# A change to a kernel

A Trainium2 kernel in raw Bass. Each change is traced through the code before it is run; then its result is given, and at the end why.

## The inputs

From the reference program:

~~~python
D_MODEL = 1024
BATCH = 1
SEQ = 512
DEPTH = 1
MIX_WIDTH = D_MODEL
ATT_WIDTH = MIX_WIDTH // 2
GMLP_WIDTH = MIX_WIDTH - ATT_WIDTH
ATT_HEAD_DIM = 64
N_ATT_HEADS = ATT_WIDTH // ATT_HEAD_DIM
N_GMLP_GROUPS = 8
GMLP_GROUP_DIM = GMLP_WIDTH // N_GMLP_GROUPS
CHUNK = 128
Q_BLOCK = 128
D_FF = 2816
CONV_WIDTH = 3
EPS = 1e-6
Q_END = ATT_WIDTH
K_END = 2 * ATT_WIDTH
V_END = 3 * ATT_WIDTH
U_END = V_END + GMLP_WIDTH
G_END = U_END + GMLP_WIDTH
IN_COLS = G_END + N_ATT_HEADS
CHUNK_2 = 64
LEFT_CHUNKS = 8
BAND = (LEFT_CHUNKS + 1) * CHUNK_2
MLA_HEADS = 8
MLA_Q_RANK = 256
MLA_KV_RANK = 128
MLA_NOPE = 64
MLA_ROPE = 32
MLA_QK = MLA_NOPE + MLA_ROPE
MLA_V = 64
ROPE_THETA = 10000.0
CA_HEADS = 8
CA_HEAD_DIM = 64
REL_CLIP = 128
D_MIX = MLA_HEADS * MLA_V + CA_HEADS * CA_HEAD_DIM
D_IN = MLA_Q_RANK + MLA_KV_RANK + MLA_ROPE + 3 * CA_HEADS * CA_HEAD_DIM
N_MOD = 6
NEG_INF = -1e30
_drawn_inputs = setup_inputs
def setup_inputs(seed=0):
    out = dict(first_inputs(seed))
    for name, value in second_inputs(seed + 1).items():
        if name != "x":
            out[name + "_2"] = value
    return out
def setup_inputs(seed=0):
    import zlib
    import numpy as np
    out = dict(_drawn_inputs(seed))
    spreads = {}
    factors = {'norm_mix_g': 3.442,
     'gmlp_norm_g': 8.0,
     'norm_ffn_g': 4.451,
     'conv_b': 8.0,
     'g_attn_norm_2': 6.946,
     'g_q_latent_2': 8.0,
     'g_kv_latent_2': 5.34,
     'g_mla_q_2': 8.0,
     'g_mla_k_2': 8.0,
     'g_ca_q_2': 8.0,
     'g_ca_k_2': 8.0,
     'conv_b_2': 17.98,
     'g_mlp_norm_2': 6.337}
    for name, (base, spread) in spreads.items():
        noise = np.random.default_rng([zlib.crc32(name.encode()), seed]).standard_normal(out[name].shape)
        drawn = base * np.exp(spread * noise) if base else spread * noise
        out[name] = __import__('jax').numpy.asarray(drawn.astype(out[name].dtype))
    for name, factor in factors.items():
        out[name] = (out[name] * factor).astype(out[name].dtype)
    return out
~~~

## The kernel

This version passes the check below. Parts that the changes do not touch are left out, as marked.

~~~python
from contextlib import ExitStack
import numpy as np
import concourse.bass as bass
from concourse import mybir
ALU = mybir.AluOpType
ACT = mybir.ActivationFunctionType
F32 = mybir.dt.float32
F32R = mybir.dt.float32r
BF16 = mybir.dt.bfloat16
I32 = mybir.dt.int32
AX_X = mybir.AxisListType.X
P = 128
D = 1024
T = 512
KD = D // P
# ... lines 16 to 19 left out
FF = 2816
KF = FF // P
UP_TILES = 2 * KF
EPS = 1e-6
MLA_QK = 96
ROPE = 32
# ... lines 26 to 34 left out
H = T // 2
# ... lines 36 to 67 left out
def build(nc, xT, cols_in, stream1, down1, stream2, down2, ada, c_row, w_spatial_T, b_spatial_rows, positions, rel_rows, outT):
    ctx = ExitStack()
    with ctx:
# ... lines 71 to 74 left out
        psum = ctx.enter_context(nc.psum_tensor("psum", [P, 8, 512], F32))
        bank = [psum[:, b, :] for b in range(8)]
        SS_BANKS = bank[2:4]
        SS_FINAL = bank[6]
        def half(j):
            return slice(H * j, H * j + H)
        cols = sb("cols", [P, n_cols])
        mod_sum = sb("mod_sum", [P, 2, N_ADA])
        mod = sb("mod", [P, 6, KD])
# ... lines 84 to 89 left out
        final_w = sb("final_w", [P, KD])
        sb("to_row", [P, ROW_PAD])
        h = sb("h", [P, KD, T])
        xh = sb("xh", [P, KD, T], F32R)
        xl = sb("xl", [P, KD, T], F32R)
# ... lines 95 to 98 left out
        scratch = [sb(f"scratch{s}", [P, T]) for s in range(4)]
        ss_acc = sb("ss_acc", [P, T])
        ss_final = sb("ss_final", [P, T])
# ... lines 102 to 109 left out
        with ExitStack() as s:
            acth = sb("acth", [P, KF, T], F32R, s)
            actl = sb("actl", [P, KF, T], F32R, s)
# ... lines 113 to 178 left out
        rel_high, rel_low = sem("rel_high"), sem("rel_low")
        out_done = sem("out_done")
        setup1, setup2 = sem("setup1"), sem("setup2")
        c_landed, csil_done, csil_moved = sem("c_landed"), sem("csil_done"), sem("csil_moved")
        class Stage:
# ... lines 184 to 191 stand in the diff
            s = Stage()
            s.mm, s.h = sems(name, "mm", "h")
            return s
        def up_stage(name, w, b):
            s = Stage()
# ... lines 197 to 203 stand in the diff
        p1 = Stage()
        p1.mm, p1.act, p1.dve = sems("p1", "mm", "act", "dve")
        p2 = Stage()
        p2.mm, p2.dve = sems("p2", "mm", "dve")
        forget = Stage()
        forget.act, forget.dve = sems("forget", "act", "dve")
        decay = Stage()
        decay.hi, decay.dve, decay.head = sems("decay", "hi", "dve", "head")
        gate = Stage()
        gate.sq, gate.sum, gate.rstd, gate.done = sems("gate", "sq", "sum", "rstd", "done")
        mixing = Stage()
        mixing.mm, mixing.bias, mixing.done = sems("mixing", "mm", "bias", "done")
        att = Stage()
        att.qk, att.max, att.exp, att.rinv, att.norm, att.pt, att.ptc, att.pv = sems("att", "qk", "max", "exp", "rinv", "norm", "pt", "ptc", "pv")
        heads = Stage()
        heads.hi, heads.lo = sems("heads", "hi", "lo")
        mix = Stage()
        mix.hi, mix.lo = sems("mix", "hi", "lo")
# ... lines 222 to 225 left out
        rope.dve, rope.sq = sems("rope", "dve", "sq")
        head = Stage()
        head.sq, head.ss, head.root, head.rstd, head.pre, head.done = sems("head", "sq", "ss", "root", "rstd", "pre", "done")
        lat = Stage()
        lat.hi, lat.lo = sems("lat", "hi", "lo")
# ... lines 231 to 257 left out
        OUT_BANKS = bank[3:7]
        PIECES = [(KD - 2, 0, OUT_BANKS[2]), (KD - 1, 0, OUT_BANKS[3]), (KD - 2, 1, OUT_BANKS[0]), (KD - 1, 1, OUT_BANKS[1])]
        WHOLE = KD - 2
        DOWN_PIECES = [bank[5], bank[7]]
# ... lines 262 to 269 left out
        def head_tiles(a, p):
            if a == 0:
                return oh[:, p, :], ol[:, p, :]
            k = (None, 4, 0)[a] + p
            return xh[:, k, :], xl[:, k, :]
# ... lines 275 to 282 stand in the diff
        @block.sync
        def _(sp):
            def chunk(source, j, n, slot, width, first=False):
                if not first:
                    sp.wait_ge(lo_done, n - 1)
                sp.dma_start(raw[slot][:, 0:width], source[bass.ds(j * P, P), :]).then_inc(landed[slot], 16)
            def ada_tile(a, b, first=False):
                if not first:
                    sp.wait_ge(ada_red, (a - 1) * 2)
                sp.dma_start(ada_raw[:, b, :], ada[bass.ds(a * P, P), :]).then_inc(ada_landed[b], 16)
            def stream(source, base, j0, count, with_ada=None):
                with sp.Fori(0, count // 2) as i:
# ... lines 295 to 298 left out
            for j in range(2):
                sp.dma_start(h[:, :, half(j)], xT[:, half(j)].rearrange("(k p) t -> p k t", p=P)).then_inc(x_landed[j], 16)
                chunk(stream1, j, j, j, CHUNK, first=True)
# ... lines 302 to 304 left out
            for b in range(2):
                ada_tile(b, b, first=True)
# ... lines 307 to 319 left out
            stream(stream1, 0, BASE1["up"] + 2, KF - 2, ada_up)
# ... lines 321 to 327 left out
            stream(stream2, base, BASE2["up"] - base, KF)
# ... lines 329 to 334 left out
        def _(pool):
            def low(n, slot, w=CHUNK):
                pool.wait_ge(hi_done, n + 1)
                pool.tensor_tensor(wl[slot][:, 0:w], raw[slot][:, 0:w], wh[slot][:, 0:w].bitcast(F32), ALU.subtract).then_inc(lo_done, 1)
# ... lines 339 to 369 left out
            pool.tensor_tensor(wl[0][:, 0:w], raw[0][:, 0:w], wh[0][:, 0:w].bitcast(F32), ALU.subtract).then_inc(lo_first, 1)
            pool.wait_ge(hi_done, 1)
            pool.tensor_tensor(wl[0][:, w:], raw[0][:, w:], wh[0][:, w:].bitcast(F32), ALU.subtract).then_inc(lo_done, 1)
# ... lines 373 to 382 left out
            pool.wait_ge(res_down1.h, KD + 1)
# ... lines 384 to 407 left out
            def rel_parts(hd):
# ... lines 409 to 414 left out
                pool.tensor_tensor(low[:, :], source[:, :], high[:, :].bitcast(F32), ALU.subtract).then_inc(rel_low, 1)
# ... lines 416 to 426 left out
        def _(act):
            def high(n, slot, i16=None):
                w = chunk_width(n)
                if i16 is None:
                    act.wait_ge(landed[slot], 16 * (n // 2 + 1))
                    act.activation(wh[slot][:, 0:w], raw[slot][:, 0:w], ACT.Copy).then_inc(hi_done, 1)
                else:
                    act.wait_ge(landed[slot], i16 + 16 * (n // 2 + 1))
                    act.activation(wh[slot][:, 0:w], raw[slot][:, 0:w], ACT.Copy).then_inc(hi_done, 1)
            def split_next(n, used, value, i=None, per=2):
                if n + 2 >= N_CHUNKS:
                    return
                act.wait_ge(used, value)
                high(n + 2, n % 2, None if i is None else i * (16 * per // 2))
            def split_quarter(n, x, used, value):
                m, w = n + 2, CHUNK // 4
                if x == 0:
                    act.wait_ge(used, value)
                    act.wait_ge(landed[m % 2], 16 * (m // 2 + 1))
                ins = act.activation(wh[m % 2][:, w * x:w * x + w], raw[m % 2][:, w * x:w * x + w], ACT.Copy)
                if x == 3:
                    ins.then_inc(hi_done, 1)
            def quarters(n, used, value):
                return {KD + x: lambda x=x: split_quarter(n, x, used, value) for x in range(4)}
# ... lines 451 to 464 stand in the diff
                    if x in aside:
                        aside[x]()
                    if x == KD - 1:
# ... lines 468 to 476 stand in the diff
            def attend(a, prob, probT, neg_max, row_sum, col0, beside=None, before=None):
                def turned(step):
                    V, w = unit(a, step - TURN_LAG), width(step - TURN_LAG)
                    act.wait_ge(att.pt, V + 1)
                    if V >= 2:
                        act.wait_ge(att.pv, V - 1)
                    act.activation(probT[V % 2][:, :, 0:w], TURN_BANKS[:, :, 0:w], ACT.Copy).then_inc(att.ptc, 1)
                for step in range(STEPS + LAG):
# ... lines 485 to 489 left out
                    if step < STEPS:
# ... lines 491 to 493 left out
                        for e in range(2):
                            c = col0 + 2 * step + e
                            act.wait_ge(att.max, 2 * V + e + 1)
                            act.activation(prob[V % 4][:, e, 0:w], scores_banks(a, V)[e][:, 0:w], ACT.Exp, bias=neg_max[:, c:c + 1],
                                           scale=1.0, accum_out=row_sum[:, c:c + 1]).then_inc(att.exp, 1)
                    if beside is not None:
                        beside(step)
                    if turning and a == 0:
                        turned(step)
                    if step > TB + LAG - 1 and (step - LAG) % TB == 0:
                        heads_high(a, (step - LAG) // TB - 1)
                heads_high(a, PAIRS - 1)
            def piece(res, norm, x):
                m, j, _ = PIECES[x]
                square(norm, m, res.h, WHOLE + x + 1, WHOLE + x + 1, half(j))
            def residual_out(res, norm, base):
                for c in range(KD // 2):
                    if c < KD // 2 - 1:
                        for m in (2 * c, 2 * c + 1):
                            square(norm, m, res.h, m + 1, m + 1)
                        split_next(base + c, res.mm, 2 * c + 2)
                piece(res, norm, 0)
# ... lines 516 to 518 left out
            def after_out(res, norm, base):
                return {3: lambda: piece(res, norm, 3)} | quarters(base + KD // 2 - 1, res.mm, WHOLE + len(PIECES))
            def residual_down(res, norm, base, asides=()):
                def tile(m, base, i=None):
                    for e in range(2):
                        split_next(base + e, res.mm, m * 2 + (e + 1), i)
                    if norm is not None:
                        square(norm, m, res.h, m + 1, m + 1)
                tile(0, base)
                tile(1, base + 2)
                for m, aside in enumerate(asides):
                    aside()
                    tile(2 + m, base + 2 * (2 + m))
                m0 = 2 + len(asides)
                with act.Fori(0, KD - 1 - m0) as i:
                    tile(i + m0, base + 2 * m0, i)
                if norm is not None:
                    split_next(base + 2 * KD - 2, res.mm, 2 * KD - 1)
# ... lines 537 to 543 stand in the diff
                                       scale=col(L.w, i * 12 + (3 * r + 2))).then_inc(L.base, 1)
                    start(0)
                    split_next(base, L.mm, i * 4 + 2, i_landed)
# ... lines 547 to 561 stand in the diff
            act.wait_ge(setup1, 5)
            def input_squares(j):
                act.wait_ge(x_landed[j], 16)
                for k in range(KD):
                    n = KD * j + k
                    if k >= 4:
                        act.wait_ge(norm_mix.acc, n - 2)
                    act.activation(sq_room(n), h[:, k, half(j)], ACT.Square).then_inc(norm_mix.sq, 1)
# ... lines 570 to 572 left out
            act.activation(wh[0][:, 0:w], raw[0][:, 0:w], ACT.Copy).then_inc(hi_first, 1)
            act.activation(wh[0][:, w:], raw[0][:, w:], ACT.Copy).then_inc(hi_done, 1)
            norm_rsqrt(norm_mix, 0, eps_c)
            norm_high(norm_mix, eps_c, None, {3: lambda: input_squares(1), KD - 2: lambda: high(1, 1)})
            act.wait_ge(c_landed, 16)
            act.activation(csil[:, :], c_raw, ACT.Exp, scale=-1.0).then_inc(csil_done, 1)
            act.wait_ge(csil_done, 1)
            act.activation(csil[:, :], csil[:, :], ACT.Ln, bias=ones[:, 0:1]).then_inc(csil_done, 1)
            act.wait_ge(csil_done, 2)
            act.activation(csil[:, :], csil[:, :], ACT.Exp, scale=-1.0).then_inc(csil_done, 1)
# ... lines 583 to 598 left out
            rsqrt(vrs[:, :], vsum[:, :], HD, eps_c, gate.rstd, 0)
            act.wait_ge(forget.dve, 1)
            act.activation(lf[0][:, :], bank[4][:, :], ACT.Abs, bias=col("b_forget")).then_inc(forget.act, 1)
            act.wait_ge(forget.act, 1)
            act.activation(lf[0][:, :], lf[0][:, :], ACT.Exp, scale=-1.0).then_inc(forget.act, 1)
            act.wait_ge(forget.act, 2)
            act.activation(lf[0][:, :], lf[0][:, :], ACT.Ln, bias=ones[:, 0:1]).then_inc(forget.act, 1)
            act.wait_ge(forget.dve, 4)
            act.activation(dec_q[:, :], dec_all[:, :], ACT.Copy).then_inc(decay.hi, 1)
            split_next(5, p1.mm, P1["v0"])
            split_next(6, p1.mm, P1["v"][3])
            def queries(p):
                act.wait_ge(p1.mm, P1["q"][p])
                act.activation(q1[:, p, :], (bank[0] if p == 0 else NEXT_BANK)[:, :], ACT.Copy, scale=HD ** -0.5).then_inc(p1.act, 1)
# ... lines 613 to 618 left out
            def beside(step):
# ... lines 620 to 623 left out
                if 0 <= t < 4:
                    act.wait_ge(p1.mm, P1["k"][PAIRS - 1])
                    act.wait_ge(mixing.done, t + 1)
                    act.activation(xh[:, 4 + t, :], scratch[t][:, :], ACT.Copy).then_inc(mix.hi, 1)
            attend(0, prob1, probT1, neg_max1, row_sum1, 0, beside, next_queries)
            residual_out(res_out1, norm_ffn, BASE1["out"])
            norm_high(norm_ffn, eps_c, None, after_out(res_out1, norm_ffn, BASE1["out"]))
            up(up1, BASE1["up"])
            def cosines():
# ... lines 633 to 635 left out
                act.activation(q_trig[64:96, :], turn[64:96, :], ACT.Sin, bias=halfpi_c[64:96, :], scale=-1.0).then_inc(trig.act, 1)
                act.activation(k_trig[0:64, :], turn[0:64, :], ACT.Sin, bias=halfpi_c[0:64, :], scale=-1.0).then_inc(trig.act, 1)
# ... lines 638 to 643 left out
            residual_down(res_down1, norm_final, BASE1["down"], (cosines, sines))
            def load_rel(hd):
                if hd >= 2:
                    act.wait_ge(rel_low, hd - 1)
                src = bass.AP(rel_rows.tensor, hd * REL_LEN, [[1, P], [1, T - 64]])
                act.dma_start(rel[hd % 2][:, 0:T - 64], src).then_inc(rel_landed[hd % 2], 16)
                src = bass.AP(rel_rows.tensor, hd * REL_LEN + T - 64, [[1, 64], [1, 64]])
                act.dma_start(rel[hd % 2][0:64, T - 64:T], src).then_inc(rel_landed[hd % 2], 16)
            norm_rsqrt(norm_attn2, 0, eps2_c)
            def last_half():
                square(norm_final, KD - 1, res_down1.h, KD + 1, KD, half(1))
            norm_high(norm_attn2, eps2_c, 0, {3: last_half} | quarters(N1 + N_DOWN - 1, res_down1.mm, 2 * KD + 1))
            act.wait_ge(res_down1.h, KD + 1)
            load_rel(0)
            load_rel(1)
            act.wait_ge(norm_final.ss, 1)
            rsqrt(ss_acc[:, :], SS_FINAL[:, :], D, eps_c, norm_final.rstd, 0)
            base = N1 + N_DOWN
            def head_square(out, tile, mm):
                act.wait_ge(p2.mm, mm)
                act.activation(out, tile, ACT.Square).then_inc(head.sq, 1)
            def head_root(job, width, ss_bank, times=1):
# ... lines 666 to 668 left out
                r = scratch[job % 4]
                act.activation(r[:, :], ss_bank[:, :], ACT.Ln, bias=(eps_c if times == 1 else eps64_c)[:, :],
                               scale=float(times * times) / width).then_inc(head.root, 1)
                act.wait_ge(head.root, job + 1)
                act.activation(r[:, :], r[:, :], ACT.Exp, scale=-0.5).then_inc(head.rstd, 1)
            split_next(base, p2.mm, P2["rope"])
            head_square(sq2[0][:, :], bank[0][:, :], P2["kv"])
            for b in range(2):
                act.activation(sqk[b][64:P, :], bank[1][64:P, :], ACT.Square).then_inc(rope.sq, 1)
            split_next(base + 1, p2.mm, P2["ql"][1])
            head_square(sq2[1][:, :], bank[2][:, :], P2["ql"][0])
            act.wait_ge(norm_attn2.lo, 2 * KD)
            head_square(scratch[3][:, :], bank[3][:, :], P2["ql"][1])
# ... lines 682 to 684 left out
            act.activation(kvh[:, :], scratch[0][:, :], ACT.Copy).then_inc(lat.hi, 1)
            for t in range(2):
                act.wait_ge(head.pre, 2 + t)
                act.activation(qlh[:, t, :], scratch[2 + t][:, :], ACT.Copy).then_inc(lat.hi, 1)
            act.wait_ge(lat.lo, 3)
            for p in range(PAIRS + 1):
# ... lines 691 to 697 left out
                if p:
                    for which in range(2):
                        x = job_c(p - 1, which)
                        head_root(x, HD, SS_BANKS[which], 1 if which else 8)
# ... lines 702 to 729 left out
            residual_out(res_out2, norm_mlp2, BASE2["out"])
            norm_high(norm_mlp2, eps_c, 3, after_out(res_out2, norm_mlp2, BASE2["out"]))
# ... lines 732 to 734 left out
        def _(dve):
            def ada_sum(a):
                dve.wait_ge(ada_landed[a % 2], 16 * (a // 2 + 1))
                if a == ADA_EARLY:
                    dve.wait_ge(csil_moved, 2)
                for e in range(2):
                    c = csil[:, T * e:T * e + T] if a < ADA_EARLY else CSIL_HALVES[e][:, :]
                    part = ada_raw[:, a % 2, T * e:T * e + T]
                    dve.tensor_tensor_reduce(part, part, c, 1.0, 0.0, ALU.mult, ALU.add, mod_sum[:, e, a:a + 1]).then_inc(ada_red, 1)
            def zero(norm, acc):
                dve.memset(acc[:, :], 0.0).then_inc(norm.acc, 1)
# ... lines 746 to 752 stand in the diff
                        aside()
                    if x < 2 * KD:
                        j, k = x // KD, x % KD
                        if k == 0:
# ... lines 757 to 771 stand in the diff
                    dve.tensor_tensor(h[:, m, tokens], h[:, m, tokens], b[:, tokens], ALU.add).then_inc(res.h, 1)
                else:
                    dve.scalar_tensor_tensor(h[:, m, tokens], b[:, tokens], mod[:, gain, bass.ds(m, 1)], h[:, m, tokens], ALU.mult, ALU.add).then_inc(res.h, 1)
            def piece(res, norm, gain, x):
                m, j, b = PIECES[x]
                add_residual(res, m, b, WHOLE + x + 1, gain, half(j))
                add_square(norm, ss_acc, WHOLE + x, half(j))
            def residual_out(res, norm, gain, ada_too):
                zero(norm, ss_acc)
                for m in range(WHOLE):
                    if ada_too and m in (0, 4):
                        ada_sum(m // 2 + 2)
                        ada_sum(m // 2 + 3)
                    if ada_too and m == 4:
                        for e in range(2):
                            dve.tensor_copy(CSIL_HALVES[e][:, :], csil[:, T * e:T * e + T]).then_inc(csil_moved, 1)
                    add_residual(res, m, (FIRST_OUT[m] if m < 2 else OUT_BANKS[m % 4]), m + 1, gain)
                    add_square(norm, ss_acc, m)
                for x in range(len(PIECES) - 1):
                    piece(res, norm, gain, x)
            def residual_down(res, gain):
                with dve.Fori(0, KD // 2) as i:
                    for r in range(2):
                        add_residual(res, i * 2 + r, bank[4 + r], i * 4 + (2 * r + 2), gain)
# ... lines 796 to 802 stand in the diff
                zero(norm, ss_final)
                dve.memset(ss_acc[:, :], 0.0).then_inc(weighted_acc, 1)
                def tiles(m0, i, count=2):
                    for r in range(count):
                        m = i * 2 + (m0 + r)
                        add_residual(res, m, bank[4 + (m0 + r) % 2], i * 4 + (2 * m0 + 2 * r + 2), None)
                        add_weighted(m, m, norm)
                tiles(0, 0, 1)
                early()
                tiles(1, 0, 1)
                with dve.Fori(0, KD // 2 - 2) as i:
                    tiles(2, i)
                late()
                tiles(KD - 2, 0, 1)
                last_half(res, norm, 0)
            def last_half(res, norm, j):
                add_residual(res, KD - 1, DOWN_PIECES[j], 2 * KD + j, None, half(j))
                add_weighted(KD - 1 + j, KD - 1, norm, half(j))
            def up(L, ada_too):
                def four_tiles(i, ada_tiles):
                    def conv(r):
                        for tap in (1, 0):
                            d = 2 - tap
                            if tap == 1:
                                dve.wait_ge(L.base, i * 4 + (r + 1))
                            else:
                                dve.wait_ge(L.tap, i * 4 + (r + 1))
                            dve.scalar_tensor_tensor(scratch[r][:, d:T], bank[r][:, 0:T - d], col(L.w, i * 12 + (3 * r + tap)),
                                                     scratch[r][:, d:T], ALU.mult, ALU.add).then_inc(L.tap if tap else L.conv, 1)
# ... lines 832 to 841 stand in the diff
                    conv(1)
                    for x in ada_tiles[2:4]:
                        ada_sum(x)
                    conv(2)
                    gated(2)
                    conv(3)
                    gated(3)
                    low(2)
                    low(3)
                if ada_too:
                    for i in range(KF // 2):
                        four_tiles(i, range(ADA_EARLY + 4 * i, min(ADA_EARLY + 4 * i + 4, N_ADA)))
                else:
                    with dve.Fori(0, KF // 2) as i:
                        four_tiles(i, ())
            def heads_low(a, p):
                high, low = head_tiles(a, p)
                dve.wait_ge(heads.hi, PAIRS * a + p + 1)
                dve.tensor_tensor(low, HEADS_BANKS[p % 2][:, :], high.bitcast(F32), ALU.subtract).then_inc(heads.lo, 1)
            def attend(a, prob, neg_max, row_sum, col0, before=None, beside=None):
                for step in range(STEPS + LAG):
# ... lines 863 to 876 left out
                    if NORM_LAG <= step < STEPS + NORM_LAG:
# ... lines 878 to 882 left out
                        dve.tensor_scalar(prob[V % 4][:, 0, 0:w], prob[V % 4][:, 0, 0:w], row_sum[:, c:c + 1], None, ALU.mult).then_inc(att.norm, 1)
                        dve.tensor_scalar(prob[V % 4][:, 1, 0:w], prob[V % 4][:, 1, 0:w], row_sum[:, c + 1:c + 2], None, ALU.mult).then_inc(att.norm, 1)
# ... lines 885 to 887 left out
            def mix_low(e0, count, tile0, source):
                for e in range(count):
                    dve.wait_ge(mix.hi, e0 + e + 1)
                    dve.tensor_tensor(xl[:, tile0 + e, :], source(e)[:, :], xh[:, tile0 + e, :].bitcast(F32), ALU.subtract).then_inc(mix.lo, 1)
            zero(norm_mix, ss_acc)
            def input_sums(j):
                for n in range(KD * j, KD * j + KD):
                    dve.wait_ge(norm_mix.acc, n + 1)
                    dve.wait_ge(norm_mix.sq, n + 1)
                    dve.tensor_tensor(ss_acc[:, half(j)], ss_acc[:, half(j)], sq_room(n), ALU.add).then_inc(norm_mix.acc, 1)
# ... lines 898 to 901 left out
            dve.tensor_tensor(csil[:, :], csil[:, :], c_raw, ALU.mult).then_inc(csil_done, 1)
# ... lines 903 to 905 left out
            for t in range(TB):
                dve.wait_ge(p1.act, 3 + t)
                dve.tensor_tensor(scratch[2 + t % 2][:, :], vg[:, t, :], vg[:, t, :], ALU.mult).then_inc(gate.sq, 1)
                dve.wait_ge(gate.sq, t + 1)
                dve.tensor_reduce(vsum[:, HEADS * t:HEADS * t + HEADS], scratch[2 + t % 2][:, :].rearrange("p (g d) -> p g d", g=HEADS),
                                  AX_X, ALU.add).then_inc(gate.sum, 1)
            dve.wait_ge(p1.mm, P1["f"])
            dve.tensor_scalar(lf[1][:, :], bank[4][:, :], col("b_forget"), 0.0, ALU.add, ALU.min).then_inc(forget.dve, 1)
            dve.memset(scratch[0][:, :], 1.0).then_inc(forget.dve, 1)
            dve.wait_ge(forget.act, 3)
            dve.wait_ge(forget.dve, 2)
            dve.tensor_tensor(lf[1][:, :], lf[1][:, :], lf[0][:, :], ALU.subtract).then_inc(forget.dve, 1)
            dve.wait_ge(forget.dve, 3)
            dve.tensor_tensor_scan(dec_all[:, :], scratch[0][:, :], lf[1][:, :], 0.0, ALU.mult, ALU.add).then_inc(forget.dve, 1)
            dve.wait_ge(decay.hi, 1)
            dve.tensor_tensor(lf[0][:, :], dec_all[:, :], dec_q[:, :].bitcast(F32), ALU.subtract).then_inc(decay.dve, 1)
            dve.wait_ge(decay.dve, 1)
            dve.tensor_scalar(dec_all[0:32, :], dec_q[0:32, :].bitcast(F32), -1.0, None, ALU.mult).then_inc(decay.dve, 1)
            dve.tensor_scalar(dec_all[32:64, :], lf[0][32:64, :], -1.0, None, ALU.mult).then_inc(decay.dve, 1)
# ... lines 925 to 927 left out
            dve.tensor_scalar(dec_q[0:64, :], dec_all[0:64, :], 0.0, 1.0, ALU.mult, ALU.add).then_inc(decay.dve, 1)
            dve.wait_ge(decay.dve, 6)
            dve.wait_ge(gate.rstd, 2)
            for t in range(TB):
                groups = vg[:, t, :].rearrange("p (g d) -> p g d", g=HEADS)
                dve.tensor_tensor(groups, groups,
                                  vrs[:, HEADS * t:HEADS * t + HEADS].rearrange("p (g c) -> p g c", c=1).broadcast_to([P, HEADS, HD]),
                                  ALU.mult).then_inc(gate.done, 1)
# ... lines 936 to 939 left out
            for t in range(4):
                dve.wait_ge(mixing.mm, t + 1)
                dve.scalar_tensor_tensor(scratch[t][:, :].rearrange("p (n i) -> p n i", n=TB), MIX_BANKS[t][:, :].rearrange("p (n i) -> p n i", n=TB),
                                         col("gmlp_g", t), bsp[:, t:t + 1, :].broadcast_to([P, TB, P]), ALU.mult, ALU.add).then_inc(mixing.bias, 1)
                dve.wait_ge(mixing.bias, t + 1)
                dve.tensor_tensor(scratch[t][:, :], scratch[t][:, :], u_sb[:, t, :], ALU.mult).then_inc(mixing.done, 1)
# ... lines 946 to 949 left out
            def decay_head(hd):
                if hd < HEADS:
                    dve.tensor_scalar(dec_k[hd % 4][:, :], dec_all[:, :], col("head_row", hd), None, ALU.mult).then_inc(decay.head, 1)
# ... lines 953 to 958 left out
            def beside(step):
# ... lines 960 to 962 left out
                if 0 <= t < 4:
                    mix_low(t, 1, 4 + t, lambda e: scratch[t])
            attend(0, prob1, neg_max1, row_sum1, 0, next_keys, beside)
            residual_out(res_out1, norm_ffn, None, True)
            norm_tiles(norm_ffn, lambda k: col("ffn_g", k), None, lambda: piece(res_out1, norm_ffn, None, 3))
# ... lines 968 to 970 left out
            dve.tensor_tensor(mod[:, :, :], mod_sum[:, 0, :].rearrange("p (j k) -> p j k", j=6),
                              cols[:, a:a + 6 * KD].rearrange("p (j k) -> p j k", j=6), ALU.add).then_inc(mod_done, 1)
            dve.wait_ge(mod_done, 1)
            dve.tensor_tensor(mod[:, :, :], mod[:, :, :], mod_sum[:, 1, :].rearrange("p (j k) -> p j k", j=6), ALU.add).then_inc(mod_done, 1)
            dve.wait_ge(mod_done, 2)
            for j, g in enumerate(("attn2_g", "mlp2_g")):
                a = COLS[g][0]
                dve.scalar_tensor_tensor(modA[:, j, :], mod[:, 3 * j + 1, :], 1.0, cols[:, a:a + KD], ALU.add, ALU.mult).then_inc(mod_done, 1)
            a = COLS["final_g"][0]
            gains = cols[:, a:a + KD]
            dve.tensor_tensor(final_w[:, :], gains, gains, ALU.mult).then_inc(mod_done, 1)
            dve.wait_ge(mod_done, 5)
            dve.tensor_scalar(final_w[:, :], final_w[:, :], EPS, None, ALU.add).then_inc(mod_done, 1)
            dve.tensor_tensor(modA[:, 0, :], modA[:, 0, :], gains, ALU.mult).then_inc(mod_done, 1)
# ... lines 985 to 988 left out
            def angles():
                dve.wait_ge(pos_landed, 16)
                steps = [
                    lambda: dve.tensor_copy(ang, pos_i),
                    lambda: dve.tensor_scalar(ang, ang, col("inv_freq"), None, ALU.mult),
                    lambda: dve.tensor_scalar(turn, ang, float(0.5 / np.pi), TURNS, ALU.mult, ALU.add),
                    lambda: dve.tensor_scalar(turn, turn, -TURNS, None, ALU.add),
                    lambda: dve.scalar_tensor_tensor(ang, turn, -C1, ang, ALU.mult, ALU.add),
                    lambda: dve.scalar_tensor_tensor(ang, turn, -C2, ang, ALU.mult, ALU.add),
                    lambda: dve.scalar_tensor_tensor(ang, turn, -C3, ang, ALU.mult, ALU.add),
# ... lines 999 to 1003 left out
                dve.memset(q_trig[0:64, :], 1.0).then_inc(trig.dve, 1)
            def trig_rows():
                dve.wait_ge(trig.act, 5)
                dve.wait_ge(trig.dve, 9)
                dve.tensor_scalar(q_trig, q_trig, col("mq_g"), col("q_sign"), ALU.mult, ALU.mult).then_inc(trig.row, 1)
                dve.tensor_scalar(k_trig, k_trig, col("mkr_g"), col("k_sign"), ALU.mult, ALU.mult).then_inc(trig.row, 1)
            residual_down_final(res_down1, norm_final, angles, trig_rows)
            norm_tiles(norm_attn2, lambda k: modA[:, 0, k:k + 1], lambda k: mod[:, 0, k:k + 1], lambda: last_half(res_down1, norm_final, 1))
            dve.wait_ge(trig.row, 2)
            dve.wait_ge(rope.sq, 2)
            dve.tensor_tensor(k_rope[64:P, :], bank[1][64:P, :], k_trig[64:P, :], ALU.mult).then_inc(rope.dve, 1)
            dve.tensor_tensor(turn[64:P, :], bank[1][0:64, :], k_trig[0:64, :], ALU.mult).then_inc(rope.dve, 1)
            dve.wait_ge(rope.dve, 2)
            dve.tensor_tensor(k_rope[64:P, :], k_rope[64:P, :], turn[64:P, :], ALU.add).then_inc(rope.dve, 1)
            def head_rstd(job):
                dve.wait_ge(head.rstd, job + 1)
                return scratch[job % 4]
            r = head_rstd(JOB_KV)
            dve.scalar_tensor_tensor(r[:, :], bank[0][:, :], col("kvl_g"), r[:, :], ALU.mult, ALU.mult).then_inc(head.pre, 1)
            r = head_rstd(JOB_QL)
            for t in range(2):
                dve.scalar_tensor_tensor(scratch[2 + t][:, :], bank[2 + t][:, :], col("ql_g", t), r[:, :], ALU.mult, ALU.mult).then_inc(head.pre, 1)
            dve.wait_ge(lat.hi, 1)
            dve.tensor_tensor(kvl[:, :], scratch[0][:, :], kvh[:, :].bitcast(F32), ALU.subtract).then_inc(lat.lo, 1)
            for t in range(2):
                dve.wait_ge(lat.hi, 2 + t)
                dve.tensor_tensor(qll[:, t, :], scratch[2 + t][:, :], qlh[:, t, :].bitcast(F32), ALU.subtract).then_inc(lat.lo, 1)
            dve.wait_ge(norm_final.rstd, 2)
            for k in range(KD):
                dve.scalar_tensor_tensor(h[:, k, :], h[:, k, :], col("final_g", k), ss_acc[:, :], ALU.mult, ALU.mult).then_inc(norm_final.tmp, 1)
            for p in range(PAIRS):
                for which, (out, g) in enumerate(((cq, "cq_g"), (ck, "ck_g"))):
                    r = head_rstd(job_c(p, which))
                    dve.scalar_tensor_tensor(out[:, p, :], bank[c_bank(p) + which][:, :], col(g), r[:, :], ALU.mult, ALU.mult).then_inc(head.done, 1)
# ... lines 1038 to 1044 left out
            for hd in range(HEADS):
# ... lines 1046 to 1050 left out
                dve.tensor_tensor(mq[:, hd, :], tile[:, :], q_trig, ALU.mult).then_inc(head.pre, 1)
                dve.wait_ge(head.pre, 4 + 2 * hd)
                dve.tensor_tensor(mq[:, hd, :], mq[:, hd, :], r[:, :], ALU.mult).then_inc(head.done, 1)
                tile = bank[m_bank(hd) + 1]
                r = head_rstd(job_m(hd, 1))
                dve.scalar_tensor_tensor(mk[0:64, hd, :], tile[0:64, :], col_at("mk_g", 0, 64), r[0:64, :], ALU.mult, ALU.mult).then_inc(head.pre, 1)
                dve.tensor_tensor(mk[64:P, hd, :], k_rope[64:P, :], r[64:P, :], ALU.mult).then_inc(head.done, 1)
            attend(2, prob2, neg_max2, row_sum2, 2 * STEPS)
            dve.wait_ge(norm_final.tmp, KD)
            residual_out(res_out2, norm_mlp2, 2, False)
            norm_tiles(norm_mlp2, lambda k: modA[:, 1, k:k + 1], lambda k: mod[:, 3, k:k + 1], lambda: piece(res_out2, norm_mlp2, 2, 3))
# ... lines 1062 to 1064 left out
        def _(pe):
            def split_product(out, lhs, rhs, first, last):
                for n, (a, b) in enumerate(((0, 0), (0, 1), (1, 0))):
                    ins = pe.matmul(out, lhs[a], rhs[b], start=first and n == 0, stop=last and n == 2)
# ... lines 1069 to 1078 left out
            def normed_pair(banks, slot, mm, norm, aside):
                for j in range(2):
                    for k in range(KD):
                        if j == 0 and k == 3:
                            aside()
                        pe.wait_ge(norm.lo, KD * j + k + 1)
# ... lines 1085 to 1101 left out
            def norm_sum(norm, j, acc, count):
                pe.wait_ge(acc, count)
                pe.matmul(SS_BANKS[j][:, half(j)], ones[:, :], ss_acc[:, half(j)], start=True, stop=True).then_inc(norm.ss, 1)
            def attend(a, ready, scores, bias, v, prob, probT, ident, beside=None):
                for step in range(STEPS + LAG):
                    if step < STEPS:
# ... lines 1108 to 1116 left out
                        for e in range(2):
                            bias(p, i, e, outs[e], w).then_inc(att.qk, 1)
# ... lines 1119 to 1129 left out
                    if step >= LAG:
                        V, p, i = unit(a, step - LAG), (step - LAG) // TB, (step - LAG) % TB
                        pe.wait_ge(att.ptc, V + 1)
                        if p >= 2 and i == 0:
                            pe.wait_ge(heads.lo, PAIRS * a + p - 1)
# ... lines 1135 to 1150 left out
            def out_begins(base, a, step):
                if step < STEPS:
                    return
                if step == STEPS:
                    pe.wait_ge(lo_done, base + 1)
                    if a == 0:
                        pe.wait_ge(mix.lo, 4)
                    else:
                        pe.wait_ge(heads.lo, PAIRS * a)
                    pe.wait_ge(att.exp, 2 * unit(a, STEPS - 1))
                first_out(base, a, PAIRS + step - STEPS)
            def residual_out(res, norm, base, a):
                for k in range(PAIRS):
                    pe.wait_ge(heads.lo, PAIRS * a + k + 1)
# ... lines 1165 to 1178 left out
                for x, (m, j, b) in enumerate(PIECES):
                    pe.wait_ge(res.h, WHOLE - 3 + x)
                    if x == 3:
                        norm_sum(norm, 0, norm.acc, WHOLE + 3)
                    features_tile(b, n % 2, m % 2, half(j), inputs).then_inc(res.mm, 1)
            def residual_down(L, res, base, norm):
                def two_tiles(i, first=False):
                    m0, c0 = (0, base) if first else (2, base + 4)
                    for r in range(2):
                        for e in range(2):
# ... lines 1189 to 1192 left out
                            for kk in range(KF // 2):
                                k = KF // 2 * e + kk
                                if first and r == 0:
                                    pe.wait_ge(L.lo, k + 1)
# ... lines 1197 to 1207 left out
                for m, j, e in ((KD - 2, None, 0), (KD - 2, None, 1), (KD - 1, 1, 0), (KD - 1, 0, 0), (KD - 1, 0, 1), (KD - 1, 1, 1)):
# ... lines 1209 to 1212 left out
                    out, tokens = (bank[4], slice(0, T)) if j is None else (DOWN_PIECES[j], half(j))
# ... lines 1214 to 1223 left out
            def up(L, norm, base):
                def chunks(count, i, first=False):
                    c0 = 0 if first else 2
                    for c in range(count):
                        pe.wait_ge(lo_done, i * count + (base + c0 + c + 1))
                        for e in range(2):
                            r = 2 * (c % 2) + e
                            m = c0 // 2 + c // 2
                            if not first:
                                pe.wait_ge(L.conv, i * (2 * count) + (4 * m + r - 3))
# ... lines 1234 to 1445 left out
def kernel(**inputs):
# ... lines 1447 to 1500 left out
    half = ROPE // 2
# ... lines 1502 to 1504 left out
    scale = f32(MLA_QK ** -0.5)
# ... lines 1506 to 1532 left out
~~~

## The check

Each version is built for the chip and then run in the instruction-level simulator with its race detector on. The run must end, and the outputs must be finite and agree with the reference within bounds. A version can fail by a data race, a semaphore race, a deadlock, NaN or inf, wrong values, a read of memory that it has not written, or a refusal by the build. The simulator fills memory that was never written with NaN and refuses most reads of bytes that still belong to an earlier tile.

## Change 1, to the kernel above

~~~diff
--- before.py
+++ after.py
@@ -184,8 +184,9 @@
             pass
         def sems(stage, *names):
             return [sem(f"{stage}_{x}") for x in names]
-        def norm_stage(name):
+        def norm_stage(name, tile_banks=(5, 6)):
             s = Stage()
+            s.tiles = tile_banks
             s.sq, s.acc, s.ss, s.rstd, s.tmp, s.hi, s.lo = sems(name, "sq", "acc", "ss", "rstd", "tmp", "hi", "lo")
             return s
         def residual_stage(name):
@@ -197,7 +198,8 @@
             s.w, s.b = w, b
             s.mm, s.base, s.tap, s.conv, s.silu, s.gated, s.hi, s.lo = sems(name, "mm", "base", "tap", "conv", "silu", "gated", "hi", "lo")
             return s
-        norm_mix, norm_ffn, norm_final, norm_attn2, norm_mlp2 = [norm_stage(x) for x in ("nmix", "nffn", "nfin", "natt", "nmlp")]
+        norm_mix, norm_ffn, norm_final, norm_attn2, norm_mlp2 = [
+            norm_stage(*x) for x in (("nmix", (6, 7)), ("nffn",), ("nfin",), ("natt", (4, 5)), ("nmlp",))]
         mod_done = sem("mod_done")
         res_out1, res_down1, res_out2, res_down2 = [residual_stage(x) for x in ("ro1", "rd1", "ro2", "rd2")]
         up1, up2 = up_stage("up1", "conv_w", "conv_b"), up_stage("up2", "conv_w2", "conv_b2")
@@ -275,8 +277,12 @@
         CSIL_HALVES = [ss_final, bank[7]]
         c_raw = k1[:, 0:D // T, :].rearrange("p k t -> p (k t)")
         q1_room = [q1[:, b, 0:H] for b in range(4)]
-        def norm_tile(x):
-            return scratch[2 + x % 2][:, half(x // 2 % 2)]
+        SQUARES = bank[0]
+        GATES = bank[5:7]
+        def norm_tile(norm, x):
+            return bank[norm.tiles[x % 2]][:, half(x // 2 % 2)]
+        def rstd(j):
+            return SS_BANKS[j][:, half(j)]
         def sq_room(n):
             return scratch[n // 2 % 2][:, half(n % 2)] if n < KD else q1_room[n % 4]
         block = ctx.enter_context(nc.Block())
@@ -451,14 +457,14 @@
             def square(norm, m, ready, value, added, tokens=slice(0, T)):
                 act.wait_ge(ready, value)
                 act.wait_ge(norm.acc, added)
-                act.activation(scratch[0][:, tokens], h[:, m, tokens], ACT.Square).then_inc(norm.sq, 1)
+                act.activation(SQUARES[:, tokens], h[:, m, tokens], ACT.Square).then_inc(norm.sq, 1)
             def rsqrt(out, mean_of, width, eps, done, count, times=1):
                 act.activation(out, mean_of, ACT.Ln, bias=eps[:, :], scale=float(times * times) / width).then_inc(done, 1)
                 act.wait_ge(done, count + 1)
                 act.activation(out, out, ACT.Exp, scale=-0.5).then_inc(done, 1)
             def norm_rsqrt(norm, j, eps):
                 act.wait_ge(norm.ss, j + 1)
-                rsqrt(scratch[1][:, half(j)], SS_BANKS[j][:, half(j)], D, eps, norm.rstd, 2 * j)
+                rsqrt(rstd(j), rstd(j), D, eps, norm.rstd, 2 * j)
             def norm_high(norm, eps, shift=None, aside=()):
                 for x in range(2 * KD):
                     j, k = x // KD, x % KD
@@ -468,9 +474,9 @@
                         norm_rsqrt(norm, 1, eps)
                     act.wait_ge(norm.tmp, x + 1)
                     if shift is None:
-                        act.activation(xh[:, k, half(j)], norm_tile(x), ACT.Copy).then_inc(norm.hi, 1)
+                        act.activation(xh[:, k, half(j)], norm_tile(norm, x), ACT.Copy).then_inc(norm.hi, 1)
                     else:
-                        act.activation(xh[:, k, half(j)], norm_tile(x), ACT.Identity, bias=mod[:, shift, k:k + 1]).then_inc(norm.hi, 1)
+                        act.activation(xh[:, k, half(j)], norm_tile(norm, x), ACT.Identity, bias=mod[:, shift, k:k + 1]).then_inc(norm.hi, 1)
             def heads_high(a, p):
                 act.wait_ge(att.pv, unit(a, TB * (p + 1)))
                 act.activation(head_tiles(a, p)[0], HEADS_BANKS[p % 2][:, :], ACT.Copy).then_inc(heads.hi, 1)
@@ -537,7 +543,7 @@
                     square(norm, KD - 1, res.h, KD, KD, half(0))
             def up(L, base):
                 act.preload_act_table(ACT.Silu)
-                def four_tiles(i, base, i_landed=None):
+                def four_tiles(i, base, i_landed=None, first=False):
                     def start(r):
                         act.wait_ge(L.mm, i * 4 + (r + 1))
                         act.activation(scratch[r][:, :], bank[r][:, :], ACT.Identity, bias=col(L.b, i * 4 + r),
@@ -547,15 +553,18 @@
                     start(1)
                     for r in range(2):
                         act.wait_ge(L.conv, i * 4 + (r + 1))
-                        act.activation(scratch[r][:, :], scratch[r][:, :], ACT.Silu).then_inc(L.silu, 1)
+                        if not first:
+                            act.wait_ge(L.lo, i * 2 + (r - 1))
+                        act.activation(GATES[r][:, :], scratch[r][:, :], ACT.Silu).then_inc(L.silu, 1)
                     start(2)
                     split_next(base + 1, L.mm, i * 4 + 4, i_landed)
                     start(3)
                     for r in range(2):
                         act.wait_ge(L.gated, i * 2 + (r + 1))
-                        act.activation(acth[:, i * 2 + r, :], scratch[2 + r][:, :], ACT.Copy).then_inc(L.hi, 1)
-                with act.Fori(0, KF // 2 - 1) as i:
-                    four_tiles(i, base, i)
+                        act.activation(acth[:, i * 2 + r, :], GATES[r][:, :], ACT.Copy).then_inc(L.hi, 1)
+                four_tiles(0, base, first=True)
+                with act.Fori(0, KF // 2 - 2) as i:
+                    four_tiles(i + 1, base + 2, i)
                 four_tiles(KF // 2 - 1, base + KF - 2)
             act.dma_start(cols[:, :], cols_in).then_inc(cols_landed, 16)
             act.preload_act_table_set(LN_EXP)
@@ -746,7 +755,7 @@
             def add_square(norm, acc, n, tokens=slice(0, T)):
                 dve.wait_ge(norm.acc, n + 1)
                 dve.wait_ge(norm.sq, n + 1)
-                dve.tensor_tensor(acc[:, tokens], acc[:, tokens], scratch[0][:, tokens], ALU.add).then_inc(norm.acc, 1)
+                dve.tensor_tensor(acc[:, tokens], acc[:, tokens], SQUARES[:, tokens], ALU.add).then_inc(norm.acc, 1)
             def norm_tiles(norm, scale, shift=None, aside=None):
                 for x in range(2 * KD + 1):
                     if x == 3 and aside is not None:
@@ -757,15 +766,15 @@
                             dve.wait_ge(norm.rstd, 2 * j + 2)
                         if x >= 4:
                             dve.wait_ge(norm.lo, x - 3)
-                        dve.scalar_tensor_tensor(norm_tile(x), h[:, k, half(j)], scale(k), scratch[1][:, half(j)], ALU.mult, ALU.mult).then_inc(norm.tmp, 1)
+                        dve.scalar_tensor_tensor(norm_tile(norm, x), h[:, k, half(j)], scale(k), rstd(j), ALU.mult, ALU.mult).then_inc(norm.tmp, 1)
                     if x:
                         j, k = (x - 1) // KD, (x - 1) % KD
                         hi = xh[:, k, half(j)].bitcast(F32)
                         dve.wait_ge(norm.hi, x)
                         if shift is None:
-                            dve.tensor_tensor(xl[:, k, half(j)], norm_tile(x - 1), hi, ALU.subtract).then_inc(norm.lo, 1)
+                            dve.tensor_tensor(xl[:, k, half(j)], norm_tile(norm, x - 1), hi, ALU.subtract).then_inc(norm.lo, 1)
                         else:
-                            dve.scalar_tensor_tensor(xl[:, k, half(j)], norm_tile(x - 1), shift(k), hi, ALU.add, ALU.subtract).then_inc(norm.lo, 1)
+                            dve.scalar_tensor_tensor(xl[:, k, half(j)], norm_tile(norm, x - 1), shift(k), hi, ALU.add, ALU.subtract).then_inc(norm.lo, 1)
             def add_residual(res, m, b, value, gain, tokens=slice(0, T)):
                 dve.wait_ge(res.mm, value)
                 if gain is None:
@@ -796,7 +805,7 @@
             def add_weighted(n, m, norm, tokens=slice(0, T)):
                 dve.wait_ge(weighted_acc, n + 1)
                 dve.wait_ge(norm.sq, n + 1)
-                dve.scalar_tensor_tensor(ss_acc[:, tokens], scratch[0][:, tokens], final_w[:, bass.ds(m, 1)], ss_acc[:, tokens],
+                dve.scalar_tensor_tensor(ss_acc[:, tokens], SQUARES[:, tokens], final_w[:, bass.ds(m, 1)], ss_acc[:, tokens],
                                          ALU.mult, ALU.add).then_inc(weighted_acc, 1)
                 add_square(norm, ss_final, n, tokens)
             def residual_down_final(res, norm, early, late):
@@ -832,10 +841,10 @@
                     def gated(r):
                         dve.wait_ge(L.conv, i * 4 + (r + 1))
                         dve.wait_ge(L.silu, i * 2 + (r - 1))
-                        dve.tensor_tensor(scratch[r][:, :], scratch[r][:, :], scratch[r - 2][:, :], ALU.mult).then_inc(L.gated, 1)
+                        dve.tensor_tensor(GATES[r - 2][:, :], scratch[r][:, :], GATES[r - 2][:, :], ALU.mult).then_inc(L.gated, 1)
                     def low(r):
                         dve.wait_ge(L.hi, i * 2 + (r - 1))
-                        dve.tensor_tensor(actl[:, i * 2 + (r - 2), :], scratch[r][:, :], acth[:, i * 2 + (r - 2), :].bitcast(F32), ALU.subtract).then_inc(L.lo, 1)
+                        dve.tensor_tensor(actl[:, i * 2 + (r - 2), :], GATES[r - 2][:, :], acth[:, i * 2 + (r - 2), :].bitcast(F32), ALU.subtract).then_inc(L.lo, 1)
                     for x in ada_tiles[0:2]:
                         ada_sum(x)
                     conv(0)
~~~

### Trace

1. The diff, hunk by hunk.
- `norm_stage` gains `tiles`: banks (6, 7) for nmix, (4, 5) for natt, (5, 6) for the rest.
- `SQUARES = bank[0]`, `GATES = bank[5:7]`; `norm_tile` moves from `scratch[2..3]` to those banks; `rstd(j)` is `SS_BANKS[j][:, half(j)]`, bank 2 or 3.
- ScalarE `square` writes bank 0; `norm_rsqrt` runs in place in bank 2 or 3; `norm_high` reads the tile banks.
- ScalarE `up`: Silu writes `GATES[r]` after a new wait on `L.lo`; the `acth` copy reads `GATES[r]`; trip 0 is peeled.
- VectorE `add_square` and `add_weighted` read bank 0; `norm_tiles` reads `rstd(j)` and writes the tile banks; `gated` and `low` use `GATES`.

2. Are the operands legal? All new PSUM writes are fp32. The Trainium skill, "PSUM — Partial Sum Buffer", allows a VectorE instruction one tensor input from PSUM. `norm_tiles` has `h` in SBUF and `rstd(j)` in PSUM; the low part has the tile in PSUM and `hi` in SBUF; `gated`, `low`, `add_square` and `add_weighted` each have one PSUM input. GpSimd gets no new operand. No space is added.

3. The granularity of PSUM. The same skill page states that any two of TensorE, ScalarE and VectorE on one bank and quadrant at once collide, reads against reads and disjoint columns included. Every new access spans 128 partitions, so each must be ordered by bank.

4. The tile banks in `norm_tiles` against `norm_high`, for banks (5, 6):

| x | bank | half |
|---|---|---|
| 0 | 5 | 0 |
| 1 | 6 | 0 |
| 2 | 5 | 1 |
| 3 | 6 | 1 |
| 4 | 5 | 0 |
| 15 | 6 | 1 |

ScalarE reads tile x after `act.wait_ge(norm.tmp, x + 1)`. Can VectorE touch that bank during the read? VectorE issues tmp(x), then `dve.wait_ge(norm.hi, x)` and lo(x-1), then tmp(x+1), both on the other bank. Next comes `dve.wait_ge(norm.hi, x + 1)`, which means hi(x) is complete, before lo(x) and tmp(x+2). In the other direction hi(x) waits for tmp(x); lo(x-2) shares its bank and is issued before tmp(x) on VectorE's strict FIFO queue. Reuse of the same bytes at x = 4 waits `norm.lo >= 1`, the completion of lo(0). The alternation holds on every trip.

5. `rstd(j)`. `norm_rsqrt(norm, 0)` waits `norm.ss >= 1`, writes bank 2 half 0 twice with a wait between; VectorE waits `norm.rstd >= 2` at x = 0. At x = 7 ScalarE writes bank 3 after `norm.ss >= 2`, while VectorE reads bank 2; VectorE reads bank 3 from x = 8 after `rstd >= 4`. The two engines stay apart. New exposure: VectorE now reads bank 2 until x = 7 and bank 3 until x = 15. `normed_pair` waits `norm.lo >= KD * j + k + 1`, from 1 upward; which banks it writes is left out. In `up` chunk 0 maps to banks 0 and 1 (`r = 2 * (c % 2) + e`), and chunk 1 follows on TensorE after the wait for `lo >= 16`, provided chunk 0 is the normed pair.

6. Bank 3 has a second user: `OUT_BANKS = bank[3:7]`, so `PIECES` is (6, 0, bank 5), (7, 0, bank 6), (6, 1, bank 3), (7, 1, bank 4). Piece 2 is added from bank 3 with `res.h` reaching 9. The second `norm_sum` needs the last square, which is behind `res.h >= 10`. Its call is left out; the sum already went to bank 3 before the change, and `rstd` adds only later accesses.

7. nffn and nmlp tiles on banks 5 and 6 against pieces 0 and 1. tmp(0) waits `rstd >= 2`, behind `norm.ss >= 1`, behind `norm_sum(norm, 0, norm.acc, WHOLE + 3)` at 9. `norm.acc` is 1 after `zero`, 7 after six tiles, 9 after pieces 0 and 1. Both banks have been read out by then. Piece 3, run at x = 3, uses bank 4, which is not a tile bank.

8. natt tiles on banks 4 and 5 against `DOWN_PIECES = [bank[5], bank[7]]`. The TensorE order is (6,0), (6,1), (7,1,0), (7,0,0), (7,0,1), (7,1,1). `last_half(0)` reads bank 5 after `res.mm >= 16` and precedes tmp(1); the remaining matmuls and the aside at x = 3 use bank 7. Bank 4 is read for m = 6 earlier. Closed, with `rstd` depending on `weighted_acc`. nmix uses bank 7 long before `CSIL_HALVES[1]` is written in `residual_out`.

9. `SQUARES`, ScalarE against VectorE. For whole tile m, `square` waits `norm.acc >= m + 1`, the completion of add m-1, and `add_square` waits `norm.sq >= m + 1`. Pieces: x waits `acc >= 7 + x`, and add n = 6 + x raises it to 8 + x. The two engines alternate strictly even where halves differ. In the down stage `add_weighted` reads bank 0 and is followed by `add_square`, whose increment releases the next square; `last_half` waits `acc >= 8`, which is add n = 6 only. Is add n = 7 (half 0) still reading bank 0? The square also waits `res_down1.h >= 9`, from `add_residual` at x = 3, issued after add n = 7 and several instructions later on the same FIFO queue. That closes it.

10. `SQUARES` against TensorE, first use. `FIRST_OUT[m]` serves m = 0 and 1, and its banks are left out, as are the score banks. Square 0 waits `res.h >= 1`; it would clash only if `FIRST_OUT[1]` were bank 0, which the printed lines do not show.

11. `SQUARES` against TensorE, last use. Piece 3's square and add run at x = 3. The normed pair starts after `norm.lo >= 1`, produced at x = 1, and `bank[0]` is an output of `up` (`start(0)`) and of stage p2 (`head_square(sq2[0], bank[0], P2["kv"])`). In `normed_pair`, j = 0 runs first with `aside()` only at k = 3; the waits `lo >= 1, 2, 3` precede the matmuls of k = 0, 1, 2. VectorE: lo(0) at x = 1, lo(1) at x = 2, then the aside with `add_residual` (`res.h` = 10) and `add_square` on bank 0 half 1. ScalarE's `piece(res, norm, 3)` writes bank 0 half 1 after `res.h >= 10` and `acc >= 10`. TensorE's k = 0 and k = 1 matmuls wait only on `lo >= 1` and `lo >= 2`; neither the square nor the add waits on a TensorE count after them. If that pair accumulates in bank 0, nothing orders the two. The bank argument of `normed_pair` is left out; the first pair may use other banks, but ScalarE `start(0)` in trip 0 reads `bank[0]` for `L.mm >= 1`, so tile 0 of `up` is in bank 0. The bytes are disjoint (half 0 against half 1) but the bank is shared.

12. `GATES`. Trip i, r: Silu waits `L.lo >= 2i + r - 1`: trip 1 gives 1 and 2, trip 10 gives 19 and 20, the previous trip's `low` on that bank. `gated` waits `L.silu`, the copy waits `L.gated`, `low` waits `L.hi`. Trip 0 follows `L.conv`, after all norm tiles. The peeled loop runs 9 trips, i + 1 = 1..9, with `base + 2` and landed index i, matching the old counts. The removed read of `scratch[2 + r]` by `low` leaves `gated` as last reader, waited by ScalarE.

13. Weighing. Steps 4 to 9 and 12 close. Step 11 stays open: `L.lo`-free matmuls of `up` tile 0, released by `norm.lo >= 1` and `>= 2`, write bank 0 while the last piece's square and add use bank 0 half 1. This rests on chunk 0 of `up` being run through the printed per-k waits, which lines left out decide; a whole-tile wait there would close it. The forecast is a PSUM bank conflict in the first `up` stage.

Verdict before the run: it fails with a data race (chance of passing: 42 in 100).

### Result

The version failed with a data race.

~~~text
PsumBankConflict: PSUM bank conflict (core 0): Activation WRITE(psum) and the earlier PE WRITE(psum) both use PSUM bank 0, partitions 0-31, and nothing orders them: the earlier instruction is PE instruction #1092 and engine Activation is only synchronized with PE instructions through #1083.
Prior Instruction I-5134 :  PE Matmult out=[dt.float32@psum_set:[[4096, 128], [1, 256]]] in=[dt.float32r@xh_set+512:[[4096, 128], [1, 256]], dt.float32r@wl1_set+256:[[2048, 128], [1, 128]]] start_tensor_calc=False stop_tensor_calc=False tile_size=(128, 128) tile_position=(0, 0) 
Current Instruction I-981 : ACT Activation wait:S[nffn_acc]>=10 out=[dt.float32@psum_set+256:[[4096, 128], [1, 256]]] in=[dt.float32@h_set+3840:[[4096, 128], [1, 256]], 0, 1, 0] func=ActivationFunctionType.Square  update:S[nffn_sq]++1
~~~

## Trying a fix

Step 11 found this: Activation I-981, piece 3's square after `nffn_acc` >= 10, writes bank 0 half 1 beside PE #1092's half-0 matmul. Likely `last_half` half 1 repeats it at `kv`. Each square needs a bank outside that pair; its own residual bank is already read out.

~~~diff
--- before.py
+++ after.py
@@ -455,8 +455,8 @@
             def quarters(n, used, value):
                 return {KD + x: lambda x=x: split_quarter(n, x, used, value) for x in range(4)}
-            def square(norm, m, ready, value, added, tokens=slice(0, T)):
+            def square(norm, m, ready, value, added, tokens=slice(0, T), squares=SQUARES):
                 act.wait_ge(ready, value)
                 act.wait_ge(norm.acc, added)
-                act.activation(SQUARES[:, tokens], h[:, m, tokens], ACT.Square).then_inc(norm.sq, 1)
+                act.activation(squares[:, tokens], h[:, m, tokens], ACT.Square).then_inc(norm.sq, 1)
             def rsqrt(out, mean_of, width, eps, done, count, times=1):
                 act.activation(out, mean_of, ACT.Ln, bias=eps[:, :], scale=float(times * times) / width).then_inc(done, 1)
@@ -511,6 +511,6 @@
                 heads_high(a, PAIRS - 1)
             def piece(res, norm, x):
-                m, j, _ = PIECES[x]
-                square(norm, m, res.h, WHOLE + x + 1, WHOLE + x + 1, half(j))
+                m, j, b = PIECES[x]
+                square(norm, m, res.h, WHOLE + x + 1, WHOLE + x + 1, half(j), b if x == 3 else SQUARES)
             def residual_out(res, norm, base):
                 for c in range(KD // 2):
@@ -661,5 +661,5 @@
             norm_rsqrt(norm_attn2, 0, eps2_c)
             def last_half():
-                square(norm_final, KD - 1, res_down1.h, KD + 1, KD, half(1))
+                square(norm_final, KD - 1, res_down1.h, KD + 1, KD, half(1), DOWN_PIECES[1])
             norm_high(norm_attn2, eps2_c, 0, {3: last_half} | quarters(N1 + N_DOWN - 1, res_down1.mm, 2 * KD + 1))
             act.wait_ge(res_down1.h, KD + 1)
@@ -753,8 +753,8 @@
             def zero(norm, acc):
                 dve.memset(acc[:, :], 0.0).then_inc(norm.acc, 1)
-            def add_square(norm, acc, n, tokens=slice(0, T)):
+            def add_square(norm, acc, n, tokens=slice(0, T), squares=SQUARES):
                 dve.wait_ge(norm.acc, n + 1)
                 dve.wait_ge(norm.sq, n + 1)
-                dve.tensor_tensor(acc[:, tokens], acc[:, tokens], SQUARES[:, tokens], ALU.add).then_inc(norm.acc, 1)
+                dve.tensor_tensor(acc[:, tokens], acc[:, tokens], squares[:, tokens], ALU.add).then_inc(norm.acc, 1)
             def norm_tiles(norm, scale, shift=None, aside=None):
                 for x in range(2 * KD + 1):
@@ -785,5 +785,5 @@
                 m, j, b = PIECES[x]
                 add_residual(res, m, b, WHOLE + x + 1, gain, half(j))
-                add_square(norm, ss_acc, WHOLE + x, half(j))
+                add_square(norm, ss_acc, WHOLE + x, half(j), b if x == 3 else SQUARES)
             def residual_out(res, norm, gain, ada_too):
                 zero(norm, ss_acc)
@@ -803,10 +803,10 @@
                     for r in range(2):
                         add_residual(res, i * 2 + r, bank[4 + r], i * 4 + (2 * r + 2), gain)
-            def add_weighted(n, m, norm, tokens=slice(0, T)):
+            def add_weighted(n, m, norm, tokens=slice(0, T), squares=SQUARES):
                 dve.wait_ge(weighted_acc, n + 1)
                 dve.wait_ge(norm.sq, n + 1)
-                dve.scalar_tensor_tensor(ss_acc[:, tokens], SQUARES[:, tokens], final_w[:, bass.ds(m, 1)], ss_acc[:, tokens],
+                dve.scalar_tensor_tensor(ss_acc[:, tokens], squares[:, tokens], final_w[:, bass.ds(m, 1)], ss_acc[:, tokens],
                                          ALU.mult, ALU.add).then_inc(weighted_acc, 1)
-                add_square(norm, ss_final, n, tokens)
+                add_square(norm, ss_final, n, tokens, squares)
             def residual_down_final(res, norm, early, late):
                 zero(norm, ss_final)
@@ -827,5 +827,5 @@
             def last_half(res, norm, j):
                 add_residual(res, KD - 1, DOWN_PIECES[j], 2 * KD + j, None, half(j))
-                add_weighted(KD - 1 + j, KD - 1, norm, half(j))
+                add_weighted(KD - 1 + j, KD - 1, norm, half(j), DOWN_PIECES[1] if j else SQUARES)
             def up(L, ada_too):
                 def four_tiles(i, ada_tiles):
~~~

Piece 3 now squares into bank 4 and the final half into bank 7, each after `res.h` proves the residual was read. The add waits `norm.sq`; later TensorE use is likely behind `norm.lo` >= 4, issued after that add. No count or allocation changes. Earlier squares precede `norm.lo` >= 1. The risk is a later conflict that the first failure hid, in left-out bank maps such as `FIRST_OUT` or the p2 pair. Passing is more likely than not. Chance of passing: 82 in 100.

The patched version passed the check.

The pass confirms that taking the deferred half out of bank 0 cures the fault; the patched version was not run on a chip. The `last_half` twin rests on left-out lines, and no run tested its move alone. No overlap or part of the change is given up.

## Why change 1 failed

The Trainium skill, "PSUM — Partial Sum Buffer", gives the rule that decides: two engines on one bank and quadrant at once collide, even on disjoint columns. On a chip, overlap raises the collision error and the ScalarE write is mostly dropped. Before the change the deferred square went to `scratch[0]` in SBUF, which TensorE cannot write.

The trace in hindsight. Step 11 decided it, with the pair that the message names. The message also settles what that step left open: a whole-tile wait would have ordered the k = 1 matmul, so tile 0 of `up` does run through the per-k waits.

Step 11 inferred the bank from `start(0)`, the call being left out. Steps 5, 6 and 10 rested on left-out lines, step 8 guessed "`rstd` depending on `weighted_acc`", and steps 4 and 9 closed on VectorE's issue order.

Step 10's doubt about `FIRST_OUT[1]` is not settled by the printed lines: the patched version keeps the whole-tile squares in `SQUARES` and passes, but the line that names that bank is left out. Step 11 also named p2's use of bank 0 without following it; the patched version moves that last square out.

To carry over. When a scratch buffer moves from SBUF into a PSUM bank, find its last use, including one deferred into the next stage, and check that a wait orders it against the first matmul of that stage into the same bank. Between two engines, disjoint columns of one bank and quadrant give no protection.
